# A change to a kernel

A Trainium2 kernel in Tile for eight cores. Each change is traced through the code before it is run; then its result is given, and at the end why.

## The inputs

From the reference program:

~~~python
D_MODEL = 1024
BATCH = 1
SEQ = 1024
DEPTH = 2
N_A = DEPTH // 2
N_B = DEPTH - N_A
N_META = 16
A_EXPAND = 128
A_HEADS = D_MODEL // A_EXPAND
A_DV = D_MODEL // A_HEADS
A_CHUNK = 64
B_HEADS = 16
B_HDIM = D_MODEL // B_HEADS
Q_BLOCK = 128
FG_BIAS_INIT = 2.0
D_FF = ((8 * D_MODEL // 3 + 63) // 64) * 64
CONV_W = 3
EPS = 1e-6
kernel_name = "yoco_hgrn2_fox_hybrid"
_drawn_inputs = setup_float32
def setup_float32(seed: int = 0) -> dict:
    key = jax.random.key(0)
    ks = jax.random.split(key, 16)
    D = D_MODEL
    def nrm(k, shape, scale):
        return jax.random.normal(k, shape, jnp.float32) * scale
    return {
        "x": nrm(ks[0], (BATCH, SEQ, D), 1.0),
        "meta_tokens": nrm(ks[1], (N_META, D), 1.0),
        "norm_gains": 1.0 + nrm(ks[2], (DEPTH, 4, D), 0.05),
        "a_w_in": nrm(ks[3], (N_A, D, 4 * D), D ** -0.5),
        "a_lb_logits": nrm(ks[4], (N_A + 1, D), 0.1),
        "a_head_norm": 1.0 + nrm(ks[5], (N_A, D), 0.05),
        "a_w_out": nrm(ks[6], (N_A, D, D), D ** -0.5),
        "kv_norm": 1.0 + nrm(ks[7], (D,), 0.05),
        "kv_w": nrm(ks[8], (D, 2 * D + B_HEADS), D ** -0.5),
        "fg_b": FG_BIAS_INIT + nrm(ks[9], (B_HEADS,), 0.1),
        "b_w_q": nrm(ks[10], (N_B, D, D), D ** -0.5),
        "b_w_out": nrm(ks[11], (N_B, D, D), D ** -0.5),
        "ffn_w_up": nrm(ks[12], (DEPTH, D, 2 * D_FF), D ** -0.5),
        "ffn_conv": nrm(ks[13], (DEPTH, CONV_W, 2 * D_FF), CONV_W ** -0.5),
        "ffn_w_down": nrm(ks[14], (DEPTH, D_FF, D), D_FF ** -0.5),
    }
def setup_float32(seed=0):
    import zlib
    import numpy as np
    out = dict(_drawn_inputs(seed))
    spreads = {}
    factors = {}
    for name, (base, spread) in spreads.items():
        noise = np.random.default_rng([zlib.crc32(name.encode()), seed]).standard_normal(out[name].shape)
        drawn = base * np.exp(spread * noise) if base else spread * noise
        out[name] = __import__('jax').numpy.asarray(drawn.astype(out[name].dtype))
    for name, factor in factors.items():
        out[name] = (out[name] * factor).astype(out[name].dtype)
    return out
def setup_inputs():
    return {k: jnp.asarray(v).astype(jnp.bfloat16) for k, v in setup_float32(0).items()}
~~~

## The kernel

This version passes the check below. Parts that the changes do not touch are left out, as marked.

~~~python
from concourse import mybir
import concourse.bass as bass
AF = mybir.ActivationFunctionType
OP = mybir.AluOpType
BF = mybir.dt.bfloat16
F32 = mybir.dt.float32
GROUPS = [list(range(8))]
EPS = 1e-6
NEG = -1e30
MT = (128, 128, 88)
NTOK = (66, 64)
OFF = (2, 0)
def input_shard_spec():
    c8 = ("core_a", "core_b", "hbm")
    return {
        "meta_tokens": (c8, None),
        "a_lb_logits": (None, c8),
        "a_head_norm": (None, c8),
        "fg_b": (c8,),
        "b_w_q": (None, None, c8),
    }
class PE:
    def __init__(self, eng):
        self.eng, self.last = eng, None
    def matmul(self, *a, **k):
        self.last = self.eng.matmul(*a, **k)
        return self.last
    def transpose(self, *a, **k):
        self.last = self.eng.transpose(*a, **k)
        return self.last
def kernel(tc, ins, outs):
    nc = tc.nc
    V, S, P, T, SY = nc.vector, nc.scalar, nc.gpsimd, PE(nc.tensor), nc.sync
# ... lines 34 to 37 left out
    with es:
# ... lines 39 to 41 left out
        wk = es.enter_context(tc.sbuf_pool(name="wk", bufs=2))
        pbig = es.enter_context(tc.psum_pool(name="pbig", bufs=2))
        psm = es.enter_context(tc.psum_pool(name="psm", bufs=4))
        def big():
            return pbig.tile([128, 1024], F32, name="big", tag="big")
        def sm():
            return psm.tile([128, 512], F32, name="sm", tag="sm")
        def smb():
            return psm.tile([128, 1024], BF, name="smb", tag="sm")
        xr = []
        for w in range(2):
            t = wk.tile([128, 1056], BF, name="xr%d" % w, tag="mg%d" % w, bufs=1)[:, 0:1024]
            if w == 0:
                S.dma_start(out=t[0:2, :], in_=ins["meta_tokens"][:, :])
            SY.dma_start(out=t[OFF[w]:NTOK[w], :], in_=ins["x"][0, bass.ds(pid * 64 + 512 * w, 64), :])
            xr.append(t)
        pend = []
        def pump(n):
            for _ in range(min(n, len(pend))):
                d = pend.pop(0)[1]()
                if T.last is not None:
                    tc.add_manual_dep(d.ins, T.last.ins.name, mybir.DependencyInfo(mybir.DependencyClass.Sync, mybir.DependencyReason.DATA), reason="paced weight load")
        def load_cols(dst, src2d, c0, n):
            return SY.dma_start(out=dst, in_=src2d[:, bass.ds(c0, n)].rearrange("(k p) n -> p k n", p=128))
        w_in = wts.tile([128, 8, 512], BF, name="w_in", tag="w_qkv")
        for j in (1, 3, 0, 2):
            load_cols(w_in[:, :, j * 128:(j + 1) * 128], ins["a_w_in"][0], pid * 128 + 1024 * j, 128)
        def load_wo(name, src):
            t = wts.tile([128, 8, 1024], BF, name=name, tag="w_o")
            for q in range(4):
                pend.append(lambda q=q: SY.dma_start(out=t[:, 2 * q:2 * q + 2, :], in_=src[256 * q:256 * q + 256, :].rearrange("(k p) n -> p k n", p=128)))
            return t
        def load_up(l):
            t = wts.tile([128, 8, 728], BF, name="w_up%d" % l, tag="w_up")
            V.memset(t[:, :, 688:728], 0.0)
            for half in range(2):
                for q in range(2):
                    pend.append(lambda half=half, q=q: SY.dma_start(out=t[:, 4 * q:4 * q + 4, 344 * half:344 * half + 344],
                                in_=ins["ffn_w_up"][l, 512 * q:512 * q + 512, bass.ds(pid * 344 + 2752 * half, 344)].rearrange("(k p) n -> p k n", p=128)))
            return t
        def load_down(l):
            t = wts.tile([128, 8, 3, 1024], BF, name="w_dn%d" % l, tag="w_dn")
            src = ins["ffn_w_down"][l].rearrange("(s q) n -> q s n", q=344)
            for hh in range(4):
                for j in range(3):
                    pend.append(lambda j=j, hh=hh: SY.dma_start(out=t[0:MT[j], 2 * hh:2 * hh + 2, j, :], in_=src[128 * j:128 * j + MT[j], 2 * hh:2 * hh + 2, :]))
            return t
        def load_kvq():
            t = wts.tile([128, 8, 386], BF, name="w_kvq", tag="w_qkv2")
            pend.append(lambda: SY.dma_start(out=t[:, :, 0:128], in_=ins["b_w_q"][0].rearrange("(k p) n -> p k n", p=128)))
            pend.append(lambda: load_cols(t[:, :, 128:256], ins["kv_w"], pid * 128, 128))
            pend.append(lambda: load_cols(t[:, :, 256:384], ins["kv_w"], pid * 128 + 1024, 128))
            pend.append(lambda: load_cols(t[:, :, 384:386], ins["kv_w"], pid * 2 + 2048, 2))
            return t
        rows = wk.tile([128, 528], BF, name="rows", tag="ba0_0", bufs=1)[:, 0:128]
        rows2 = wk.tile([128, 514], BF, name="rows2", tag="ct1", bufs=4)[:, 0:128]
        V.memset(rows[:], 0.0)
        V.memset(rows2[:], 0.0)
        S.dma_start(out=rows[0:64, :], in_=ins["norm_gains"][:, :, :].rearrange("l i (k c) -> (l i k) c", c=128))
        S.dma_start(out=rows[64:72, :], in_=ins["kv_norm"][:].rearrange("(k c) -> k c", c=128))
        S.dma_start(out=rows[72:74, :], in_=ins["a_lb_logits"][:, :])
        S.dma_start(out=rows[74:75, :], in_=ins["a_head_norm"][:, :])
        fgb = cst.tile([128, 2], BF, name="fgb")
        onesB = cst.tile([128, 128], BF, name="onesB")
        V.memset(onesB[:], 1.0)
        onesF = cst.tile([128, 128], F32, name="onesF")
        V.memset(onesF[:], 1.0)
        identF = cst.tile([128, 128], F32, name="identF")
        P.affine_select(out=identF[:], in_=onesF[:], pattern=[[-1, 128]], compare_op=OP.is_equal, fill=0.0, base=0, channel_multiplier=1)
        identB = cst.tile([128, 128], BF, name="identB")
        P.affine_select(out=identB[:], in_=onesB[:], pattern=[[-1, 128]], compare_op=OP.is_equal, fill=0.0, base=0, channel_multiplier=1)
        nhalf = cst.tile([128, 1], F32, name="nhalf")
        V.memset(nhalf[:], -0.5)
        epsc = cst.tile([128, 1], F32, name="epsc")
        V.memset(epsc[:], EPS)
        onec = cst.tile([128, 1], F32, name="onec")
        V.memset(onec[:], 1.0)
        maskA = cst.tile([128, 4, 128], BF, name="maskA")
        mscan = cst.tile([128, 528], BF, name="mscan")
        triU = cst.tile([128, 128], F32, name="triU")
        mS = cst.tile([128, 128], BF, name="mS")
        mT = cst.tile([128, 128], BF, name="mT")
        cols = cst.tile([128, 128], F32, name="cols")
        cols2 = cst.tile([128, 128], F32, name="cols2")
        lbt = cst.tile([128, 8], F32, name="lbt")
        c1, c1n, c1m, hg = lbt[:, 2:3], lbt[:, 3:4], lbt[:, 4:5], lbt[:, 5:6]
        fgf = cst.tile([128, 2], F32, name="fgf")
        def gcol(l, i, k):
            r = (l * 4 + i) * 8 + k
            return cols[:, r:r + 1]
        def convcol(l, tap, half, j):
            r = half * 18 + j * 6 + l * 3 + tap
            return cols2[:MT[j], r:r + 1]
        def consts1():
# ... lines 136 to 149 left out
            V.memset(mscan[:, 512:513], 0.0)
            for w in range(2):
                V.memset(fS[w][:, :, 2, :], 0.0)
            V.memset(S_f[0][:], 0.0)
        def consts2():
            for half in range(2):
                for j in range(3):
                    r0 = half * 18 + j * 6
                    SY.dma_start(out=rows2[r0:r0 + 6, 0:MT[j]], in_=ins["ffn_conv"][:, :, bass.ds(pid * 344 + (2752 * half + 128 * j), MT[j])].rearrange("l c n -> (l c) n"))
            SY.dma_start(out=fgb[:], in_=ins["fg_b"][:].partition_broadcast(128))
        def consts3():
            ps = smb()
            T.transpose(ps[:, 0:128], rows2[:], identB[:])
            V.tensor_copy(out=cols2[:], in_=ps[:, 0:128])
            V.tensor_scalar(out=cols2[:, 18:36], in0=cols2[:, 18:36], scalar1=0.5, scalar2=None, op0=OP.mult)
            V.tensor_copy(out=fgf[:], in_=fgb[:])
            P.affine_select(out=triU[:], in_=onesF[:], pattern=[[1, 128]], compare_op=OP.is_ge, fill=0.0, base=0, channel_multiplier=-1)
            V.memset(mS[:], 0.0)
            V.memset(mT[:], 0.0)
            P.affine_select(out=mS[:], in_=mS[:], pattern=[[-1, 128]], compare_op=OP.is_ge, fill=NEG, base=0, channel_multiplier=1)
            P.affine_select(out=mT[:], in_=mT[:], pattern=[[1, 128]], compare_op=OP.is_ge, fill=NEG, base=0, channel_multiplier=-1)
        h = [act.tile([128, 8, NTOK[w]], F32, name="h%d" % w) for w in range(2)]
        hss = [act.tile([128, 1], F32, name="hss%d" % w) for w in range(2)]
        hbs = {}
        xa = [act.tile([128, 8, 8, NTOK[w]], BF, name="xa%d" % w, tag="xa%d" % w) for w in range(2)]
        oS = [act.tile([128, 8, NTOK[w]], BF, name="oS%d" % w) for w in range(2)]
        oR = [act.tile([128, 8, NTOK[w]], BF, name="oR%d" % w) for w in range(2)]
        fS = [act.tile([128, 8, 3, NTOK[w]], BF, name="fS%d" % w) for w in range(2)]
        fR = [act.tile([128, 8, 3, NTOK[w]], BF, name="fR%d" % w) for w in range(2)]
        S_f = [act.tile([128, 128], F32, name="S_f%d" % i) for i in range(2)]
        def gather(dst, src, pat, w):
            with tc.collective(replica_groups=GROUPS, shared_outs=[dst], sems=1, stream="w%d" % w) as cc:
                (recv,) = cc.sems
                inc = cc.remote_dma_broadcast_einops(dst, src, remote_sem=recv, repeat=pat)
                cc.wait_inc(recv, inc, acquire=[dst])
        def alltoall(dst, src, pat, w):
            with tc.collective(replica_groups=GROUPS, shared_outs=[dst], sems=1, stream="w%d" % w) as cc:
                (recv,) = cc.sems
                inc = cc.remote_dma_broadcast_einops(dst, src, remote_sem=recv, rearrange=pat)
                cc.wait_inc(recv, inc, acquire=[dst])
        def colsum(dst, sq):
            for k in range(8):
                T.matmul(dst, lhsT=sq[:, k, :], rhs=onesB[:, 0:1], start=(k == 0), stop=(k == 7))
        def rsqrt(w, name, ms):
            n = NTOK[w]
            r = wk.tile([128, 1], F32, name="%s%d" % (name, w), bufs=2)
            P.tensor_tensor(out=r[:n, :], in0=ms, in1=nhalf[:n, :], op=OP.pow)
            return r
        def spread(w, r):
            n = NTOK[w]
            p = sm()
            T.matmul(p[:, 0:n], lhsT=r[:n, :].to_broadcast([n, 128]), rhs=identF[:n, 0:n], start=True, stop=True)
            return p[:, 0:n]
        def kbc(r, n):
            return r.unsqueeze(1).to_broadcast([128, 8, n])
        def sq_tile(w):
            return wk.tile([128, 8, 66], BF, name="sqn%d" % w, tag="sqn%d" % w, bufs=1)[:, :, 0:NTOK[w]]
        def mg_tile(w):
            return wk.tile([128, 8, 66], F32, name="mg%d" % w, tag="mg%d" % w, bufs=1)[:, :, 0:NTOK[w]]
        def send(w, src, r):
            n = NTOK[w]
            xh = wk.tile([128, 528], BF, name="xh%d" % w, tag="xh%d" % w, bufs=1)[:, 0:8 * n].rearrange("p (k n) -> p k n", n=n)
            V.tensor_tensor(out=xh, in0=src, in1=kbc(r, n), op=OP.mult)
            gather(xa[w][:], xh, "R p k f -> S p R k f", w)
        def mix_norm(w, mm, per, cost, l, i, g2, last=False):
            n = NTOK[w]
            sq, mg = sq_tile(w), mg_tile(w)
            both = wk.tile([128, 1056], BF, name="both%d" % w, tag="fa%d_0" % w, bufs=1)
            mm2, hm = (both[:, 528 * x:528 * x + 8 * n].rearrange("p (k n) -> p k n", n=n) for x in range(2))
            g0 = (l * 4 + i) * 8
            for m0 in range(0, 8, per):
                mp = sm()
                for m in range(m0, m0 + per):
                    mm(m, mp[:, (m - m0) * n:(m - m0 + 1) * n])
                    if m % 2:
                        pump(1)
                v = mp[:, 0:per * n].rearrange("p (k n) -> p k n", n=n)
                ks = slice(m0, m0 + per)
                S.activation(out=sq[:, ks, :], in_=v, func=AF.Square)
                V.tensor_tensor(out=mg[:, ks, :], in0=v, in1=cols[:, g0 + m0:g0 + m0 + per].unsqueeze(2).to_broadcast([128, per, n]), op=OP.mult)
                if not last:
                    S.activation(out=mm2[:, ks, :], in_=mg[:, ks, :], func=AF.Square)
                    V.tensor_tensor(out=hm[:, ks, :], in0=mg[:, ks, :], in1=h[w][:, ks, :], op=OP.mult)
                yield cost, 0.8 if m0 + per == 8 else 0.0
            p1 = sm()
            colsum(p1[:n, 0:1], sq)
            ms = wk.tile([128, 1], F32, name="ms%d" % w, bufs=2)
            V.tensor_scalar(out=ms[:n, :], in0=p1[:n, 0:1], scalar1=1.0 / 1024, scalar2=EPS, op0=OP.mult, op1=OP.add)
            r1 = rsqrt(w, "r1_", ms[:n, :])
            if not last:
                p2 = sm()
                colsum(p2[:n, 0:1], mm2)
                colsum(p2[:n, 1:2], hm)
                u = wk.tile([128, 1], F32, name="u%d" % w, bufs=2)[:n, :]
                V.tensor_scalar(out=u, in0=p2[:n, 0:1], scalar1=r1[:n, :], scalar2=None, op0=OP.mult)
                V.scalar_tensor_tensor(out=u, in0=p2[:n, 1:2], scalar=2.0, in1=u, op0=OP.mult, op1=OP.add)
                V.tensor_scalar(out=u, in0=u, scalar1=r1[:n, :], scalar2=1.0 / 1024, op0=OP.mult, op1=OP.mult)
                V.tensor_scalar(out=hss[w][:n, :], in0=u, scalar1=hss[w][:n, :], scalar2=EPS, op0=OP.add, op1=OP.max)
                r2 = rsqrt(w, "r2_", hss[w][:n, :])
                yield 1.0, 0.6
            else:
                yield 0.4, 1.2
            b1 = spread(w, r1)
            V.tensor_tensor(out=mg, in0=mg, in1=kbc(b1, n), op=OP.mult)
            if last:
                hb = wk.tile([128, 528], BF, name="hb", tag="xh%d" % w, bufs=1)[:, 0:512].rearrange("p (k n) -> p k n", n=64)
                V.tensor_tensor(out=hb, in0=real(h[w], w), in1=real(mg, w), op=OP.add)
                hbs[w] = hb
                yield 0.3, 1.6
                return
            V.tensor_tensor(out=h[w][:], in0=h[w][:], in1=mg, op=OP.add)
            src = h[w][:]
            if g2 is not None:
                src = mg
                V.tensor_tensor(out=src, in0=h[w][:], in1=cols[:, g2:g2 + 8].unsqueeze(2).to_broadcast([128, 8, n]), op=OP.mult)
            yield 0.3, 1.2
            send(w, src, spread(w, r2))
            yield 0.3, 6.0
        def real(ap3, w):
            return ap3[:, :, OFF[w]:OFF[w] + 64]
        def stage0(w):
# ... lines 271 to 284 left out
            yield 0.3, 5.0
        def fold(wt, n0, n1, g0):
            for k in range(8):
                V.tensor_scalar(out=wt[:, k, n0:n1], in0=wt[:, k, n0:n1], scalar1=cols[:, g0 + k:g0 + k + 1], scalar2=None, op0=OP.mult)
        def proj(w, wt, c0, m, pt):
            for k in range(8):
                T.matmul(pt[:m, 0:512], lhsT=wt[:, k, c0:c0 + m], rhs=xa[w][:, :, k, OFF[w]:OFF[w] + 64], start=(k == 0), stop=(k == 7))
                if w == 0:
                    T.matmul(pt[:m, 512:528], lhsT=wt[:, k, c0:c0 + m], rhs=xa[0][:, :, k, 0:2], start=(k == 0), stop=(k == 7))
                if k in (3, 7):
                    pump(1)
        def natural(pv, offs, w, wt, a, b, off_m, xm):
            for j in range(4):
                for k in range(8):
                    for e in range(2):
                        T.matmul(pv[64 * e:64 * e + 64, offs[j]:offs[j] + b - a], lhsT=xa[w][:, 2 * j + e, k, OFF[w]:OFF[w] + 64], rhs=wt[:, k, a:b],
                                 start=(k == 0), stop=(k == 7), skip_group_check=True)
            if w == 0:
                for k in range(8):
                    T.matmul(pv[0:16, off_m:off_m + b - a], lhsT=xm[:, k, :], rhs=wt[:, k, a:b], start=(k == 0), stop=(k == 7), skip_group_check=True)
        def meta_cols():
            xm = wk.tile([128, 8, 16], BF, name="xm", bufs=1)
            V.tensor_copy(out=xm[:].rearrange("p k (r t) -> p k r t", t=2), in_=xa[0][:, :, :, 0:2].rearrange("p r k t -> p k r t"))
            return xm
        Sb = {}
        state = {"s": 0}
        def stageA(w):
            W = 528 if w == 0 else 512
            fa = [wk.tile([128, 528], F32, name="fa%d_%d" % (w, i), tag="fa%d_%d" % (w, i), bufs=1) for i in range(4)]
            ba = [wk.tile([128, 528], BF, name="ba%d_%d" % (w, i), tag="ba%d_%d" % (w, i), bufs=1) for i in range(5)]
            pf = big()
            proj(w, w_in, 128, 128, pf)
            lf, kk, b, eb = fa
            S.activation(out=lf[:, :W], in_=pf[:, :W], func=AF.Tanh, scale=0.5)
            V.tensor_scalar(out=kk[:, :W], in0=lf[:, :W], scalar1=c1n, scalar2=c1, op0=OP.mult, op1=OP.add)
            yield 2.3, 0
            pg = big()
            proj(w, w_in, 384, 128, pg)
            sg = ba[0]
            S.activation(out=sg[:, :W], in_=pg[:, :W], func=AF.Tanh, scale=0.5)
            S.preload_act_table_set("natural_log_exp_and_others")
            S.activation(out=lf[:, :W], in_=lf[:, :W], func=AF.Ln, scale=c1, bias=c1m)
            V.tensor_tensor_scan(out=b[:, :W], data0=mscan[:, :W], data1=lf[:, :W], initial=0.0, op0=OP.mult, op1=OP.add)
            V.scalar_tensor_tensor(out=sg[:, :W], in0=sg[:, :W], scalar=1.0, in1=pg[:, :W], op0=OP.add, op1=OP.mult)
            S.activation(out=eb[:, :W], in_=b[:, :W], func=AF.Exp)
            S.activation(out=b[:, :W], in_=b[:, :W], func=AF.Exp, scale=-1.0)
            yield 2.3, 0
            pq = big()
            proj(w, w_in, 0, 128, pq)
            qi, ki, ko = ba[1:4]
            V.tensor_tensor(out=kk[:, :W], in0=kk[:, :W], in1=b[:, :W], op=OP.mult)
            dec = eb[:, 63:512:64]
            V.tensor_tensor(out=ko[:, 0:512].rearrange("p (c t) -> p c t", t=64), in0=kk[:, 0:512].rearrange("p (c t) -> p c t", t=64),
                            in1=dec.unsqueeze(2).to_broadcast([128, 8, 64]), op=OP.mult)
# ... lines 339 to 345 left out
            vn = wk.tile([128, 640], BF, name="vn%d" % w, tag="vn%d" % w, bufs=1)
            S.activation(out=vn[:, 0:512], in_=pv[:, 0:512], func=AF.Copy)
            if w == 0:
                S.activation(out=vn[0:16, 512:640], in_=pv[0:16, 512:640], func=AF.Copy)
            yield 2.3, 2.0
            pk = smb()
            for j in range(4):
                T.transpose(pk[:, j * 128:(j + 1) * 128], ko[:, j * 128:(j + 1) * 128], identB[:])
            if w == 0:
                T.transpose(pk[0:16, 512:640], ko[:, 512:528], identB[:])
            kn = wk.tile([128, 640], BF, name="kn%d" % w, tag="kn%d" % w, bufs=1)
            V.tensor_copy(out=kn[:, 0:512], in_=pk[:, 0:512])
            if w == 0:
                V.tensor_copy(out=kn[0:16, 512:640], in_=pk[0:16, 512:640])
            pa = big()
            for j in range(4):
                T.matmul(pa[:, j * 128:(j + 1) * 128], lhsT=ki[:, j * 128:(j + 1) * 128], rhs=qi[:, j * 128:(j + 1) * 128], start=True, stop=True)
            if w == 0:
                T.matmul(pa[0:16, 512:528], lhsT=ki[:, 512:528], rhs=qi[:, 512:528], start=True, stop=True)
            am = ba[4]
            V.tensor_tensor(out=am[:, 0:512], in0=pa[:, 0:512], in1=maskA[:].rearrange("p j c -> p (j c)"), op=OP.mult)
            if w == 0:
                V.tensor_tensor(out=am[0:16, 512:528], in0=pa[0:16, 512:528], in1=maskA[0:16, 0, 0:16], op=OP.mult)
            yield 0.9, 1.0
            while w == 1 and "next" not in Sb:
                yield None
            Sw = wk.tile([128, 9, 128], BF, name="Sw%d" % w, tag="Sw%d" % w, bufs=1)
            def step(pd, c0, decay, slot):
                s_in, s_out = S_f[state["s"]], S_f[1 - state["s"]]
                V.scalar_tensor_tensor(out=s_out[:], in0=s_in[:], scalar=decay, in1=pd[:, c0:c0 + 128], op0=OP.mult, op1=OP.add)
                state["s"] = 1 - state["s"]
                if slot is not None:
                    P.tensor_copy(out=slot, in_=s_out[:])
            start = Sb.get("next")
            if w == 0:
                pd = sm()
                T.matmul(pd[:, 0:128], lhsT=kn[0:16, 512:640], rhs=vn[0:16, 512:640], start=True, stop=True)
                step(pd, 0, eb[:, 527:528], Sw[:, 0, :])
                start = Sw[:, 0, :]
            pd = big()
            for c in range(8):
                j, e = c // 2, c % 2
                sl = slice(64 * e, 64 * e + 64)
                T.matmul(pd[:, e * 512 + j * 128:e * 512 + (j + 1) * 128], lhsT=kn[sl, j * 128:(j + 1) * 128], rhs=vn[sl, j * 128:(j + 1) * 128], start=True, stop=True)
            s_of = [start]
            for c in range(8):
                last = (w == 1 and c == 7)
                step(pd, (c % 2) * 512 + (c // 2) * 128, eb[:, 64 * c + 63:64 * c + 64], None if last else Sw[:, c + 1, :])
                s_of.append(Sw[:, c + 1, :])
            Sb["next"] = Sw[:, 8, :]
            yield 0.7, 5.0
            po = big()
            for j in range(4):
                T.matmul(po[:, j * 128:(j + 1) * 128], lhsT=vn[:, j * 128:(j + 1) * 128], rhs=am[:, j * 128:(j + 1) * 128], start=(j == 0), stop=True, skip_group_check=True)
                for e in range(2):
                    c = 2 * j + e
                    T.matmul(po[:, c * 64:(c + 1) * 64], lhsT=s_of[c], rhs=qi[:, c * 64:(c + 1) * 64], start=False, stop=True, skip_group_check=True)
            if w == 0:
                T.matmul(po[:, 512:528], lhsT=vn[0:16, 512:640], rhs=am[0:16, 512:528], start=True, stop=True)
            sqo, oz = ki, b
            S.activation(out=sqo[:, :W], in_=po[:, :W], func=AF.Square)
# ... lines 407 to 423 left out
        def stageC(w, l):
            ensure("wo%d" % l)
            wo = W_["wo%d" % l]
            def mm(m, dst):
                for r in range(8):
                    T.matmul(dst, lhsT=wo[:, r, m * 128:(m + 1) * 128], rhs=oR[w][:, r, :], start=(r == 0), stop=(r == 7))
            yield from mix_norm(w, mm, 4, 1.8, l, 1, (l * 4 + 2) * 8)
        u2 = act.tile([128, 6, 2], F32, name="u2")
        def stageD(w, l):
            ensure("wu%d" % l)
            wu = W_["wu%d" % l]
            def coef(tap, n):
                return cols2[:, l * 3 + tap:36:6].unsqueeze(2).to_broadcast([128, 6, n])
            hc = wk.tile([128, 6, 2], F32, name="hc%d" % w, bufs=1)
            if w == 0:
# ... lines 439 to 445 left out
                tm = [wk.tile([128, 6, 16], F32, name="tm%d" % i, bufs=1) for i in range(3)]
# ... lines 447 to 451 left out
            else:
                x0 = wk.tile([128, 6, 2], F32, name="x0", bufs=1)
                x1 = wk.tile([128, 6, 2], F32, name="x1", bufs=1)
# ... lines 455 to 458 left out
            for j in range(3):
                m = MT[j]
                y = []
                for half in range(2):
                    q = half * 3 + j
                    c0 = 344 * half + 128 * j
                    pu = sm()
                    for k in range(8):
                        T.matmul(pu[:m, 0:512], lhsT=wu[:, k, c0:c0 + m], rhs=xa[w][:, :, k, OFF[w]:OFF[w] + 64], start=(k == 0), stop=(k == 7))
                        if k == 7:
                            pump(1)
                    a2 = wk.tile([128, 514], BF, name="ct%d" % w, tag="ct%d" % w, bufs=4)
                    a1 = wk.tile([128, 514], BF, name="ct%d" % w, tag="ct%d" % w, bufs=4)
                    yy = wk.tile([128, 528], BF, name="yy", tag="ba%d_%d" % (w, half), bufs=1)
                    P.memset(a1[:m, 0:1], 0.0)
                    S.activation(out=a2[:m, 0:512], in_=pu[:m, 0:512], func=AF.Copy, scale=convcol(l, 2, half, j))
                    S.activation(out=a1[:m, 1:512], in_=pu[:m, 0:511], func=AF.Copy, scale=convcol(l, 1, half, j))
                    V.scalar_tensor_tensor(out=yy[:m, 2:512], in0=pu[:m, 0:510], scalar=convcol(l, 0, half, j), in1=a2[:m, 2:512], op0=OP.mult, op1=OP.add)
                    if w == 0:
                        V.tensor_copy(out=u2[:m, q, :], in_=pu[:m, 510:512])
                    V.tensor_tensor(out=yy[:m, 0:2], in0=a2[:m, 0:2], in1=hc[:m, q, :], op=OP.add)
                    V.tensor_tensor(out=yy[:m, 0:512], in0=yy[:m, 0:512], in1=a1[:m, 0:512], op=OP.add)
                    y.append(yy)
                    if half == 0:
                        yield 2.1, 0
                th = wk.tile([128, 528], BF, name="th", tag="ba%d_2" % w, bufs=1)
                S.activation(out=th[:m, 0:512], in_=y[0][:m, 0:512], func=AF.Tanh, scale=0.5)
                pr = wk.tile([128, 528], BF, name="pr", tag="ba%d_3" % w, bufs=1)
                V.tensor_tensor(out=pr[:m, 0:512], in0=y[0][:m, 0:512], in1=y[1][:m, 0:512], op=OP.mult)
                V.tensor_scalar(out=th[:m, 0:512], in0=th[:m, 0:512], scalar1=1.0, scalar2=None, op0=OP.add)
                V.tensor_tensor(out=fS[w][:m, :, j, OFF[w]:OFF[w] + 64], in0=th[:m, 0:512].rearrange("p (r t) -> p r t", t=64),
                                in1=pr[:m, 0:512].rearrange("p (r t) -> p r t", t=64), op=OP.mult)
                if w == 0 and j == 0:
                    V.tensor_tensor(out=tm[2][:, :, 1:16], in0=tm[2][:, :, 1:16], in1=tm[1][:, :, 0:15], op=OP.add)
                    V.tensor_tensor(out=tm[2][:, :, 2:16], in0=tm[2][:, :, 2:16], in1=tm[0][:, :, 0:14], op=OP.add)
                    tt = wk.tile([128, 3, 16], F32, name="tt", bufs=1)
                    S.activation(out=tt[:], in_=tm[2][:, 0:3, :], func=AF.Tanh, scale=0.5)
                    V.tensor_tensor(out=tm[1][:, 0:3, :], in0=tm[2][:, 0:3, :], in1=tm[2][:, 3:6, :], op=OP.mult)
                    for jj in range(3):
# ... lines 498 to 503 left out
        def stageE(w, l):
            ensure("wd%d" % l)
            wd = W_["wd%d" % l]
            def mm(m, dst):
                for r in range(8):
                    for j in range(3):
                        T.matmul(dst, lhsT=wd[:MT[j], r, j, m * 128:(m + 1) * 128], rhs=fR[w][:MT[j], r, j, :], start=(r == 0 and j == 0), stop=(r == 7 and j == 2))
            yield from mix_norm(w, mm, 2, 1.95, l, 3, None, last=(l == 1))
        KR = (slice(0, 97), slice(0, 128))
        DR = (slice(0, 64), slice(64, 128))
        AB = (64, 0)
        qA = [[act.tile([128, 528], BF, name="qA%d%d" % (w, hh)) for hh in range(2)] for w in range(2)]
        kA = [act.tile([128, 1040], BF, name="kA%d" % hh) for hh in range(2)]
        va = act.tile([128, 9, 2, 128], BF, name="va")
        shared = {}
        lsum = act.tile([128, 12, 2], F32, name="lsum")
        m4 = [act.tile([128, 128], BF, name="m4_%d" % i) for i in range(4)]
        mrow = cst.tile([128, 1], F32, name="mrow")
        def consts4():
            P.memset(va[:], 1.0)
            caug = shared["caug"] = wk.tile([128, 9, 128], BF, name="caug", tag="Sw0", bufs=1)
# ... lines 525 to 536 left out
        def stageF(w):
            ensure("kvq")
            w_kvq = W_["kvq"]
            W = 528 if w == 0 else 512
# ... lines 541 to 543 left out
            z = wk.tile([128, 5, 2], F32, name="z%d" % w, bufs=1)
# ... lines 545 to 547 left out
            for hh in range(2):
                if w == 0:
                    V.tensor_scalar(out=z[0:16, 0, 1 - hh:2 - hh], in0=pz[0:16, 8 + hh:9 + hh], scalar1=fgf[0:16, hh:hh + 1], scalar2=None, op0=OP.add)
                V.tensor_scalar(out=z[:, r0:r0 + 4, 1 - hh:2 - hh], in0=pz[:, 0:8].rearrange("p (j c) -> p j c", c=2)[:, :, hh:hh + 1], scalar1=fgf[:, hh:hh + 1], scalar2=None, op0=OP.add)
            t0 = 1 + 4 * w
            nn = 4 + r0
            a0 = 0 if w == 0 else 5
            zn = wk.tile([128, 5, 2], F32, name="zn%d" % w, bufs=1)
            V.scalar_tensor_tensor(out=zn[:, :nn, :], in0=z[:, :nn, :], scalar=-1.0, in1=z[:, :nn, :], op0=OP.mult, op1=OP.min)
            S.preload_act_table_set("natural_log_exp_and_others")
            ez = wk.tile([128, 5, 2], F32, name="ez%d" % w, bufs=1)
            S.activation(out=ez[:, :nn, :], in_=zn[:, :nn, :], func=AF.Exp)
            lz = wk.tile([128, 5, 2], F32, name="lz%d" % w, bufs=1)
            S.activation(out=lz[:, :nn, :], in_=ez[:, :nn, :], func=AF.Ln, bias=onec[:])
            ls = wk.tile([128, 5, 2], F32, name="ls%d" % w, bufs=1)
            V.scalar_tensor_tensor(out=ls[:, :nn, :], in0=z[:, :nn, :], scalar=0.0, in1=lz[:, :nn, :], op0=OP.min, op1=OP.subtract)
            if w == 0:
                V.tensor_tensor(out=ls[:, 0, :], in0=ls[:, 0, :], in1=mrow[:].to_broadcast([128, 2]), op=OP.mult)
            for i in range(nn):
                V.tensor_tensor(out=lsum[:, a0 + i + 1, :], in0=lsum[:, a0 + i, :], in1=ls[:, i, :], op=OP.add)
            yield 2.0, 0
            pq = big()
# ... lines 570 to 597 left out
            r = wk.tile([128, 2, 5, 2], F32, name="negc%d" % w, bufs=1)
# ... lines 599 to 615 left out
        def stageG(w):
            tiles = ([-1] if w == 0 else []) + list(range(4))
            po = [wk.tile([128, 528], F32, name="po", tag="fa%d_%d" % (w, 2 + hh), bufs=1) for hh in range(2)]
            tl, tMs = {}, {}
            def geom(i):
                return (16, 512, 16, 0, 16) if i < 0 else (128, 128 * i, 16 + 512 * w + 128 * (i + 1), 16 + 512 * w + 128 * i, 128)
            def p1(i):
# ... lines 623 to 625 left out
                mx = wk.tile([128, 4], F32, name="mx%d" % w, bufs=2)
                n1 = min(nk, 1024)
                for hh in range(2):
                    K = KR[hh]
# ... lines 630 to 644 left out
            def rowmax(i):
                nq, q0, nk, d0, dn = geom(i)
                m4t = m4[2 * w + i % 2]
                pt = smb()
                T.transpose(pt[:, 0:nq], m4t[:nq, :], identB[:nq, :nq])
                V.tensor_copy(out=qA[w][0][96:97, q0:q0 + nq], in_=pt[96:97, 0:nq])
                S.activation(out=qA[w][1][32:33, q0:q0 + nq], in_=pt[32:33, 0:nq], func=AF.Copy)
            def slots(i):
                return 0 if i < 0 else 4 * w + i + 1
            def probs(i):
# ... lines 655 to 661 left out
                tM = tMs[i] = wk.tile([128, 2, 128], BF, name="tM%d" % w, bufs=2)
                S.activation(out=tM[:16, :, :nq], in_=pM[:16, 0:256].rearrange("p (h q) -> p h q", q=128)[:, :, :nq], func=AF.Exp)
                tl[i] = []
                for hh in range(2):
# ... lines 666 to 671 left out
                    pt = (wk.tile([128, 640], BF, name="pT0", tag="kn0" if hh else "vn0", bufs=1) if w == 0
                          else wk.tile([128, 1152], BF, name="pT1", tag="scr1" if hh else "Sw1", bufs=1))
                    S.activation(out=pt[:, 0:128 * ns], in_=ps[:, 0:128 * ns], func=AF.Exp)
                    tl[i].append(pt)
            def values(i):
                nq, q0, nk, d0, dn = geom(i)
                ns = slots(i)
                pv = sm()
                for hh in range(2):
                    dst = pv[:, 128 * hh:128 * hh + nq]
                    T.matmul(dst, lhsT=va[:16, 0, hh, :], rhs=tMs[i][:16, hh, :nq], start=True, stop=(ns == 0))
                    for t in range(ns):
                        T.matmul(dst, lhsT=va[:, 1 + t, hh, :], rhs=tl[i][hh][:, 128 * t:128 * t + 128], start=False, stop=(t == ns - 1))
                    V.tensor_copy(out=po[hh][:, q0:q0 + nq], in_=dst)
                pump(1)
            def cost(i, per):
                return 0.07 * per * slots(i) + 0.2
# ... lines 689 to 705 left out
            W = 528 if w == 0 else 512
            lt = wk.tile([128, 528], F32, name="lt", tag="fa%d_0" % w, bufs=1)
            rl = wk.tile([128, 528], F32, name="rl", tag="fa%d_1" % w, bufs=1)
# ... lines 709 to 717 left out
        def stageZ(w):
# ... lines 719 to 723 left out
            ob = wk.tile([128, 528], BF, name="ob", tag="sqn%d" % w, bufs=1)[:, 0:512]
            V.tensor_copy(out=ob, in_=pt[:, 0:512])
            og = act.tile([128, 8, 512], BF, name="og%d" % w, tag="xa%d" % w)
# ... lines 727 to 730 left out
        W_ = {}
        def ensure(tag):
            while any(t == tag for t, _ in pend):
                pump(1)
        def with_tag(tag, load):
            n0 = len(pend)
            W_[tag] = load()
            pend[n0:] = [(tag, f) for f in pend[n0:]]
# ... lines 739 to 742 left out
        def folded_kvq():
            ensure("kvq")
            fold(W_["kvq"], 0, 128, 32)
            fold(W_["kvq"], 128, 386, 64)
        def plan(w):
            return [("0", lambda: stage0(w), False), ("A", lambda: stageA(w), False), ("C", lambda: stageC(w, 0), False), ("D", lambda: stageD(w, 0), True),
                    ("E", lambda: stageE(w, 0), False), ("F", lambda: stageF(w), True), ("G", lambda: stageG(w), False),
                    ("c", lambda: stageC(w, 1), False), ("d", lambda: stageD(w, 1), True), ("e", lambda: stageE(w, 1), False), ("z", lambda: stageZ(w), False)]
        plans = [plan(0), plan(1)]
        after = {
# ... lines 753 to 755 left out
            (0, "D"): folded_kvq,
            (1, "C"): lambda: with_tag("wo1", lambda: load_wo("b_w_out", ins["b_w_out"][0])),
            (1, "D"): lambda: with_tag("wu1", lambda: load_up(1)),
            (1, "E"): lambda: with_tag("wd1", lambda: load_down(1)),
        }
        def first(n0, n1):
            return 1 if n1 in "CEcdez" or (n1 == "G" and n0 in "dez") else 0
        pos, cur, ready, now = [0, 0], [None, None], [0.0, 0.0], 0.0
        def order(can):
            if len(can) == 1:
                return can
            f = first(plans[0][pos[0]][0], plans[1][pos[1]][0])
            return sorted(can, key=lambda w: (max(ready[w], now), w != f))
        with tc.manual_schedule(engines={mybir.EngineType.PE}):
            while pos[0] < 11 or pos[1] < 11:
                can = []
                for w in range(2):
# ... lines 773 to 800 left out
~~~

## The check

Each version is built for the chip and then run in the instruction-level simulator with its race detector on. The run must end, and the outputs must be finite and agree with the reference within bounds. A version can fail by a data race, a semaphore race, a deadlock, NaN or inf, wrong values, a read of memory that it has not written, or a refusal by the build. The simulator fills memory that was never written with NaN and refuses most reads of bytes that still belong to an earlier tile. Tile gives a tile its slot at its first write; tiles of one tag take their slots in the order in which the code first writes them, while other ready work may be reordered; a deadlock over slots is found when the kernel is built.

## Change 1, to the kernel above

~~~diff
--- before.py
+++ after.py
@@ -48,6 +48,9 @@
             return psm.tile([128, 512], F32, name="sm", tag="sm")
         def smb():
             return psm.tile([128, 1024], BF, name="smb", tag="sm")
+        def in_order(*insts):
+            for a, b in zip(insts, insts[1:]):
+                tc.add_manual_dep(b.ins, a.ins.name, mybir.DependencyInfo(mybir.DependencyClass.NoSync, mybir.DependencyReason.SCHED_ONLY), reason="table set")
         xr = []
         for w in range(2):
             t = wk.tile([128, 1056], BF, name="xr%d" % w, tag="mg%d" % w, bufs=1)[:, 0:1024]
@@ -150,7 +153,6 @@
             V.memset(mscan[:, 512:513], 0.0)
             for w in range(2):
                 V.memset(fS[w][:, :, 2, :], 0.0)
-            V.memset(S_f[0][:], 0.0)
         def consts2():
             for half in range(2):
                 for j in range(3):
@@ -176,7 +178,6 @@
         oR = [act.tile([128, 8, NTOK[w]], BF, name="oR%d" % w) for w in range(2)]
         fS = [act.tile([128, 8, 3, NTOK[w]], BF, name="fS%d" % w) for w in range(2)]
         fR = [act.tile([128, 8, 3, NTOK[w]], BF, name="fR%d" % w) for w in range(2)]
-        S_f = [act.tile([128, 128], F32, name="S_f%d" % i) for i in range(2)]
         def gather(dst, src, pat, w):
             with tc.collective(replica_groups=GROUPS, shared_outs=[dst], sems=1, stream="w%d" % w) as cc:
                 (recv,) = cc.sems
@@ -307,7 +308,6 @@
             V.tensor_copy(out=xm[:].rearrange("p k (r t) -> p k r t", t=2), in_=xa[0][:, :, :, 0:2].rearrange("p r k t -> p k r t"))
             return xm
         Sb = {}
-        state = {"s": 0}
         def stageA(w):
             W = 528 if w == 0 else 512
             fa = [wk.tile([128, 528], F32, name="fa%d_%d" % (w, i), tag="fa%d_%d" % (w, i), bufs=1) for i in range(4)]
@@ -321,11 +321,12 @@
             pg = big()
             proj(w, w_in, 384, 128, pg)
             sg = ba[0]
-            S.activation(out=sg[:, :W], in_=pg[:, :W], func=AF.Tanh, scale=0.5)
-            S.preload_act_table_set("natural_log_exp_and_others")
-            S.activation(out=lf[:, :W], in_=lf[:, :W], func=AF.Ln, scale=c1, bias=c1m)
+            tg = S.activation(out=sg[:, :W], in_=pg[:, :W], func=AF.Tanh, scale=0.5)
+            pre = S.preload_act_table_set("natural_log_exp_and_others")
+            lg = S.activation(out=lf[:, :W], in_=lf[:, :W], func=AF.Ln, scale=c1, bias=c1m)
+            in_order(tg, pre, lg)
+            V.scalar_tensor_tensor(out=sg[:, :W], in0=sg[:, :W], scalar=1.0, in1=pg[:, :W], op0=OP.add, op1=OP.mult)
             V.tensor_tensor_scan(out=b[:, :W], data0=mscan[:, :W], data1=lf[:, :W], initial=0.0, op0=OP.mult, op1=OP.add)
-            V.scalar_tensor_tensor(out=sg[:, :W], in0=sg[:, :W], scalar=1.0, in1=pg[:, :W], op0=OP.add, op1=OP.mult)
             S.activation(out=eb[:, :W], in_=b[:, :W], func=AF.Exp)
             S.activation(out=b[:, :W], in_=b[:, :W], func=AF.Exp, scale=-1.0)
             yield 2.3, 0
@@ -369,31 +370,30 @@
             yield 0.9, 1.0
             while w == 1 and "next" not in Sb:
                 yield None
-            Sw = wk.tile([128, 9, 128], BF, name="Sw%d" % w, tag="Sw%d" % w, bufs=1)
-            def step(pd, c0, decay, slot):
-                s_in, s_out = S_f[state["s"]], S_f[1 - state["s"]]
-                V.scalar_tensor_tensor(out=s_out[:], in0=s_in[:], scalar=decay, in1=pd[:, c0:c0 + 128], op0=OP.mult, op1=OP.add)
-                state["s"] = 1 - state["s"]
-                if slot is not None:
-                    P.tensor_copy(out=slot, in_=s_out[:])
-            start = Sb.get("next")
-            if w == 0:
-                pd = sm()
-                T.matmul(pd[:, 0:128], lhsT=kn[0:16, 512:640], rhs=vn[0:16, 512:640], start=True, stop=True)
-                step(pd, 0, eb[:, 527:528], Sw[:, 0, :])
-                start = Sw[:, 0, :]
+            Sw = wk.tile([128, 1152], BF, name="Sw%d" % w, tag="Sw%d" % w, bufs=1)
+            dz = lf[:, 0:512].rearrange("p (v c) -> p v c", c=8)
+            V.memset(dz[:, :, 0:1], 0.0)
+            S.activation(out=dz[:, :, 1:8], in_=eb[:, 127:512:64].unsqueeze(1).to_broadcast([128, 64, 7]), func=AF.Copy)
+            if w == 0:
+                pm = sm()
+                T.matmul(pm[:, 0:128], lhsT=kn[0:16, 512:640], rhs=vn[0:16, 512:640], start=True, stop=True)
+                S.activation(out=Sw[:, 0:128], in_=pm[:, 0:128], func=AF.Copy)
+                s_in = Sw[:, 0:128]
+            else:
+                s_in = Sb["next"]
             pd = big()
-            for c in range(8):
-                j, e = c // 2, c % 2
-                sl = slice(64 * e, 64 * e + 64)
-                T.matmul(pd[:, e * 512 + j * 128:e * 512 + (j + 1) * 128], lhsT=kn[sl, j * 128:(j + 1) * 128], rhs=vn[sl, j * 128:(j + 1) * 128], start=True, stop=True)
-            s_of = [start]
-            for c in range(8):
-                last = (w == 1 and c == 7)
-                step(pd, (c % 2) * 512 + (c // 2) * 128, eb[:, 64 * c + 63:64 * c + 64], None if last else Sw[:, c + 1, :])
-                s_of.append(Sw[:, c + 1, :])
-            Sb["next"] = Sw[:, 8, :]
-            yield 0.7, 5.0
+            for u in range(2):
+                for c in ((0, 1, 2, 3, 4, 5, 6, 7) if u == 0 else (1, 0, 3, 2, 5, 4, 7, 6)):
+                    j, e, vh = c // 2, c % 2, (c % 2) ^ u
+                    sl = slice(64 * e, 64 * e + 64)
+                    T.matmul(pd[:, 512 * vh + c:512 * vh + 512:8], lhsT=kn[sl, j * 128:(j + 1) * 128], rhs=vn[sl, j * 128 + 64 * vh:j * 128 + 64 * vh + 64],
+                             start=True, stop=True)
+            V.scalar_tensor_tensor(out=pd[:, 0:1024:8], in0=s_in, scalar=eb[:, 63:64], in1=pd[:, 0:1024:8], op0=OP.mult, op1=OP.add)
+            for vh in range(2):
+                V.tensor_tensor_scan(out=Sw[:, 128 + 512 * vh:640 + 512 * vh], data0=lf[:, 0:512], data1=pd[:, 512 * vh:512 * vh + 512], initial=0.0, op0=OP.mult, op1=OP.add)
+            s_of = [s_in] + [Sw[:, 128 + c:1152:8] for c in range(8)]
+            Sb["next"] = s_of[8]
+            yield 0.7, 2.5
             po = big()
             for j in range(4):
                 T.matmul(po[:, j * 128:(j + 1) * 128], lhsT=vn[:, j * 128:(j + 1) * 128], rhs=am[:, j * 128:(j + 1) * 128], start=(j == 0), stop=True, skip_group_check=True)
@@ -428,6 +428,7 @@
                 for r in range(8):
                     T.matmul(dst, lhsT=wo[:, r, m * 128:(m + 1) * 128], rhs=oR[w][:, r, :], start=(r == 0), stop=(r == 7))
             yield from mix_norm(w, mm, 4, 1.8, l, 1, (l * 4 + 2) * 8)
+        shared = {}
         u2 = act.tile([128, 6, 2], F32, name="u2")
         def stageD(w, l):
             ensure("wu%d" % l)
@@ -470,24 +471,22 @@
                     a2 = wk.tile([128, 514], BF, name="ct%d" % w, tag="ct%d" % w, bufs=4)
                     a1 = wk.tile([128, 514], BF, name="ct%d" % w, tag="ct%d" % w, bufs=4)
                     yy = wk.tile([128, 528], BF, name="yy", tag="ba%d_%d" % (w, half), bufs=1)
-                    P.memset(a1[:m, 0:1], 0.0)
                     S.activation(out=a2[:m, 0:512], in_=pu[:m, 0:512], func=AF.Copy, scale=convcol(l, 2, half, j))
                     S.activation(out=a1[:m, 1:512], in_=pu[:m, 0:511], func=AF.Copy, scale=convcol(l, 1, half, j))
                     V.scalar_tensor_tensor(out=yy[:m, 2:512], in0=pu[:m, 0:510], scalar=convcol(l, 0, half, j), in1=a2[:m, 2:512], op0=OP.mult, op1=OP.add)
                     if w == 0:
                         V.tensor_copy(out=u2[:m, q, :], in_=pu[:m, 510:512])
                     V.tensor_tensor(out=yy[:m, 0:2], in0=a2[:m, 0:2], in1=hc[:m, q, :], op=OP.add)
-                    V.tensor_tensor(out=yy[:m, 0:512], in0=yy[:m, 0:512], in1=a1[:m, 0:512], op=OP.add)
+                    V.tensor_tensor(out=yy[:m, 1:512], in0=yy[:m, 1:512], in1=a1[:m, 1:512], op=OP.add)
                     y.append(yy)
                     if half == 0:
+                        th = wk.tile([128, 528], BF, name="th", tag="ba%d_2" % w, bufs=1)
+                        shared["tanh"] = S.activation(out=th[:m, 0:512], in_=yy[:m, 0:512], func=AF.Tanh, scale=0.5)
+                        V.tensor_scalar(out=th[:m, 0:512], in0=th[:m, 0:512], scalar1=1.0, scalar2=None, op0=OP.add)
+                        V.tensor_tensor(out=th[:m, 0:512], in0=th[:m, 0:512], in1=yy[:m, 0:512], op=OP.mult)
                         yield 2.1, 0
-                th = wk.tile([128, 528], BF, name="th", tag="ba%d_2" % w, bufs=1)
-                S.activation(out=th[:m, 0:512], in_=y[0][:m, 0:512], func=AF.Tanh, scale=0.5)
-                pr = wk.tile([128, 528], BF, name="pr", tag="ba%d_3" % w, bufs=1)
-                V.tensor_tensor(out=pr[:m, 0:512], in0=y[0][:m, 0:512], in1=y[1][:m, 0:512], op=OP.mult)
-                V.tensor_scalar(out=th[:m, 0:512], in0=th[:m, 0:512], scalar1=1.0, scalar2=None, op0=OP.add)
                 V.tensor_tensor(out=fS[w][:m, :, j, OFF[w]:OFF[w] + 64], in0=th[:m, 0:512].rearrange("p (r t) -> p r t", t=64),
-                                in1=pr[:m, 0:512].rearrange("p (r t) -> p r t", t=64), op=OP.mult)
+                                in1=y[1][:m, 0:512].rearrange("p (r t) -> p r t", t=64), op=OP.mult)
                 if w == 0 and j == 0:
                     V.tensor_tensor(out=tm[2][:, :, 1:16], in0=tm[2][:, :, 1:16], in1=tm[1][:, :, 0:15], op=OP.add)
                     V.tensor_tensor(out=tm[2][:, :, 2:16], in0=tm[2][:, :, 2:16], in1=tm[0][:, :, 0:14], op=OP.add)
@@ -515,7 +514,6 @@
         qA = [[act.tile([128, 528], BF, name="qA%d%d" % (w, hh)) for hh in range(2)] for w in range(2)]
         kA = [act.tile([128, 1040], BF, name="kA%d" % hh) for hh in range(2)]
         va = act.tile([128, 9, 2, 128], BF, name="va")
-        shared = {}
         lsum = act.tile([128, 12, 2], F32, name="lsum")
         m4 = [act.tile([128, 128], BF, name="m4_%d" % i) for i in range(4)]
         mrow = cst.tile([128, 1], F32, name="mrow")
@@ -554,9 +552,14 @@
             a0 = 0 if w == 0 else 5
             zn = wk.tile([128, 5, 2], F32, name="zn%d" % w, bufs=1)
             V.scalar_tensor_tensor(out=zn[:, :nn, :], in0=z[:, :nn, :], scalar=-1.0, in1=z[:, :nn, :], op0=OP.mult, op1=OP.min)
-            S.preload_act_table_set("natural_log_exp_and_others")
+            pre = None
+            if w == 0:
+                pre = S.preload_act_table_set("natural_log_exp_and_others")
+                in_order(shared["tanh"], pre)
             ez = wk.tile([128, 5, 2], F32, name="ez%d" % w, bufs=1)
-            S.activation(out=ez[:, :nn, :], in_=zn[:, :nn, :], func=AF.Exp)
+            ex = S.activation(out=ez[:, :nn, :], in_=zn[:, :nn, :], func=AF.Exp)
+            if pre is not None:
+                in_order(pre, ex)
             lz = wk.tile([128, 5, 2], F32, name="lz%d" % w, bufs=1)
             S.activation(out=lz[:, :nn, :], in_=ez[:, :nn, :], func=AF.Ln, bias=onec[:])
             ls = wk.tile([128, 5, 2], F32, name="ls%d" % w, bufs=1)
@@ -759,7 +762,7 @@
             (1, "E"): lambda: with_tag("wd1", lambda: load_down(1)),
         }
         def first(n0, n1):
-            return 1 if n1 in "CEcdez" or (n1 == "G" and n0 in "dez") else 0
+            return 1 if n1 in "CEcd" or (n1 == "G" and n0 in "dez") or (n1 == "e" and n0 != "z" and n0 != "e") else 0
         pos, cur, ready, now = [0, 0], [None, None], [0.0, 0.0], 0.0
         def order(can):
             if len(can) == 1:
~~~

### Trace

1. Hunks in order.
 - `in_order`: a helper adding NoSync edges.
 - `S_f`, its memset and `state`: removed.
 - stageA gate: edges tg→pre→lg; the `sg` multiply moves ahead of the scan.
 - stageA state: `Sw` becomes [128,1152] under the same tag; `lf` is reused as decay table `dz`; `pd` gets an interleaved (v c) layout over two banks; two scans replace eight steps; the yield changes 5.0→2.5.
 - `shared = {}`: moves before stageD.
 - stageD: the `a1` column-0 memset goes, the add starts at column 1, `th` is computed in half 0, `pr` goes.
 - stageF: preload only for w=0, with edges.
 - `first`: priorities for n1 "e" and "z" change.

2. Helper. `tc.add_manual_dep(b.ins, a.ins.name, ...)` has the argument sense of `pump`, where `d.ins` waits on `T.last`. The later instruction depends on the earlier one. tg, pre and lg are traced in that order on one engine, so no cycle forms, and NoSync suffices for queue order on ScalarE, which the Trainium skill's PSUM page calls strict FIFO. Whether `preload_act_table_set` returns an object with `.ins` is not printed; small residual doubt.

3. Moved multiply. `sg` is read and rewritten after its Tanh, with `pg` still live. The scan needs `lf` and `mscan` only. The swap shares no written bytes.

4. Decay table. `dz = lf[:, 0:512]` viewed [128,64,8], flat index 8v+c. Column c=0 gets 0.0. `eb[:, 127:512:64]` names 127, 191, ..., 511: seven values, chunk ends 64c+63 for c=1..7, matching `dz[:, :, 1:8]`. All 512 floats are written. Does anything still need the logs in `lf`? The printed reader is the first scan, which precedes in program order, and Tile tracks the write-after-read. Part of stageA is left out (339 to 345, 407 to 423); no printed line reads the logs in `lf` again.

5. pd columns. The target `pd[:, 512*vh+c:512*vh+512:8]` has 64 columns per matmul. rhs is `vn[sl, j*128+64*vh : +64]`, 64 wide; lhsT is 64 partitions by 128. For c=0, u=0: vh=0, columns 0,8,...,504. For c=3, u=0: e=1, vh=1, columns 515,...,1019. For u=1, c=6: vh=1, columns 518,...,1022. Over both passes every c meets both vh, so 16×64=1024 columns are written once. Each output stays in one bank. Each `start=True` clears bits over the bank but not data, so earlier columns survive; nothing accumulates.

6. Do two row tiles meet in one bank? e selects partitions 0 to 63 or 64 to 127, that is, row tile 0 or 64. Before, e and bank coincided. Now in u=0 e=0 goes to bank 0 and e=1 to bank 1; in u=1 they swap. Tile gives two TensorE instructions only queue order, and the skill's PSUM page says different row tiles must not access a bank at once. At the seam the order is c=6 (row 0, bank 0), c=7 (row 64, bank 1), c=1 (row 64, bank 0), c=0 (row 0, bank 1). c=1 uses the row groups of c=7, so it cannot stream beside it, and c=7 starts after c=6. The TensorE page states matmuls are monotone in start and end, so c=6 ends no later than c=7. By then bank 0 has no row-0 writer streaming. c=0 starts after c=1, which follows c=7, the last row-64 writer of bank 1. Had u=1 begun with c=0, c=7 and c=0 would have been neighbours in bank 1 with different row tiles; the order (1,0,3,2,...) avoids that. Within each pass neighbours use different banks. The seam is covered by row-group occupancy and ordered starts, not by a semaphore; a detector demanding an explicit order could object.

7. Seed. `V.scalar_tensor_tensor(out=pd[:, 0:1024:8], in0=s_in, scalar=eb[:, 63:64], in1=pd[...])`: 128 columns, 0,...,1016, index v=0..127. One tensor input is PSUM, the other SBUF; output is 4-byte; exact in-place. For w=0, `s_in` is `Sw[:, 0:128]`, the meta outer product: the old step multiplied a zero state by decay and added the same product. For w=1, `Sb["next"]` is `Sw[:, 135:1152:8]` of w=0, and the `while` yield holds w=1 until it exists.

8. Scan. For vh=0, element 8v: 0·previous + pd, a reset onto the seeded chunk-0 state. Element 8v+3: state·decay3 + pd. Element 8v+7 is the state after chunk 7. vh=1 does v=64..127 into columns 640 to 1151. Operands are fp32 SBUF and fp32 PSUM; output is bf16 SBUF. VectorE computes in fp32 internally, and the old slots were bf16 too; the only new rounding is the state carried from meta into chunk 0 and from w=0 into w=1. That is a few rounding units. Could the builder refuse a bf16 scan output as low-precision accumulation? The Trainium skill does not say; a residual risk.

9. Consumers. `s_of[c]` for c≥1 is `Sw[:, 128+c-1:1152:8]`, 128 columns, last 1016+128+c-1 ≤ 1151. For w=1 columns 0 to 127 of its `Sw` are unwritten, but `s_of[0]` is the w=0 tile, so they are not read. An LDWEIGHTS with step 8 is legal. `caug` shares tag Sw0; the last reader of Sw0 is still w=1's stageA, traced in code order, and the release waits for it.

10. PSUM slots. `pm` takes one sm slot, `pd` one big slot, as before, each with readers that need no later PE work. The PE order holds no new dependence.

11. stageD columns. `a1` is written at 1:512 and now read at 1:512 only. `yy[:, 0:2]` = a2+hc, 2:512 from the earlier fused op, then 1:512 adds `a1`. Column 0 formerly added zero. No unwritten byte is read.

12. `th`. Tag ba_2, one buffer. For j=1 the first write must wait for the `fS` multiply of j=0, traced earlier, with no dependence on the new tile. (tanh+1)·y0·y1 equals the old product up to rounding order; the 0.5 sits in `cols2[:, 18:36]`, untouched. Lines 498 to 503 are left out.

13. stageF preload. `shared["tanh"]` is set in stageD, which precedes F for w=0; the Tanh found there was traced earlier, whichever window. No cycle. For w=1 no preload is given; the printed Tanh calls in stageD likewise have none, and the skill's ScalarE page says a back-end pass loads a set before every activation that needs one.

14. `first` only orders choices in the trace, at late stages of window 1. `wd1` is registered after (1,"E"), which lies before n1 can be "e", so `W_` keys exist. PSUM slots follow trace order.

15. Weighing. No certain fault was met. The riskiest new access is the swapped-bank second pass of `pd`; it is closed by `(1, 0, 3, 2, 5, 4, 7, 6)`, which starts on the row tile that c=7 used, together with in-order matmul start and end. Remaining doubts are a strict row-tile check, then a builder check on the bf16 scan. The forecast is a pass.

Verdict before the run: it passes the check (chance of passing: 73 in 100).

### Result

The version failed with a data race.

~~~text
concourse.bass_interp.WorkerRaceCondition: Worker process crashed during simulation: 1 (exit code 1), 3 (exit code 1), 4 (exit code 1), 5 (exit code 1), 6 (exit code 1), 7 (exit code 1), 8 (exit code 1)
Worker 1 raised bass_rust.PsumBankConflict: PSUM bank conflict (core 0): PE WRITE(big_526) and the earlier PE WRITE(big_526) both use PSUM bank 0, partitions 0-31, and nothing orders them: the earlier instruction is PE instruction #376 and engine PE is only synchronized with PE instructions through #344. PSUM collision: two Tensor Engine matmuls from different row tiles (stationary operands at SBUF partitions 0 and 64, tiling mode 64x128) write the same PSUM bank quadrant (partitions 0-127 and 0-127) without ordering. The PE array runs different row tiles of one tiling mode concurrently; on tr [cut]
Prior Instruction I-533 :  PE Matmult out=[dt.float32@big_526_set+6:[[1024, 128], [8, 64]]] in=[dt.bfloat16@vn0_456_set+384:[[640, 64], [1, 64]], dt.bfloat16@kn0_489_set+384:[[640, 64], [1, 128]]] start_tensor_calc=True stop_tensor_calc=True tile_size=(64, 128) tile_position=(0, 0) ldweights=False  layer=timed_kernel/A_0
Current Instruction I-535 :  PE Matmult out=[dt.float32@big_526_set+1:[[1024, 128], [8, 64]]] in=[dt.bfloat16@vn0_456_set+40960:[[640, 64], [1, 64]], dt.bfloat16@kn0_489_set+40960:[[640, 64], [1, 128]]] start_tensor_calc=True stop_tensor_calc=True tile_size=(64, 128) tile_position=(64, 0) ldweights=False  layer=timed_kernel/A_0
Prior Instruction Traceback:
File "kernel.py", line 789, in kernel
r = next(cur[w], 0)
File "kernel.py", line 389, in stageA
T.matmul(pd[:, 512 * vh + c:512 * vh + 512:8], lhsT=kn[sl, j * 128:(j + 1) * 128], rhs=vn[sl, j * 128 + 64 * vh:j * 128 + 64 * vh + 64],
File "kernel.py", line 26, in matmul
self.last = self.eng.matmul(*a, **k)
~~~

## Trying a fix

Step 6 names this pair. Prior I-533, PE instruction #376, is c=6 (pd+6, row tile 0); current I-535 is c=1 (pd+1, row tile 64), both bank 0. PE is synchronized only through #344: start order is no completion wait. A Vector access between the passes supplies one.

~~~diff
--- before.py
+++ after.py
@@ -384,10 +384,10 @@
             pd = big()
             for u in range(2):
-                for c in ((0, 1, 2, 3, 4, 5, 6, 7) if u == 0 else (1, 0, 3, 2, 5, 4, 7, 6)):
+                for c in range(7, -1, -1):
                     j, e, vh = c // 2, c % 2, (c % 2) ^ u
                     sl = slice(64 * e, 64 * e + 64)
                     T.matmul(pd[:, 512 * vh + c:512 * vh + 512:8], lhsT=kn[sl, j * 128:(j + 1) * 128], rhs=vn[sl, j * 128 + 64 * vh:j * 128 + 64 * vh + 64],
                              start=True, stop=True)
-            V.scalar_tensor_tensor(out=pd[:, 0:1024:8], in0=s_in, scalar=eb[:, 63:64], in1=pd[:, 0:1024:8], op0=OP.mult, op1=OP.add)
+                V.scalar_tensor_tensor(out=pd[:, 512 * u:512 * u + 512:8], in0=s_in[:, 64 * u:64 * u + 64], scalar=eb[:, 63:64], in1=pd[:, 512 * u:512 * u + 512:8], op0=OP.mult, op1=OP.add)
             for vh in range(2):
                 V.tensor_tensor_scan(out=Sw[:, 128 + 512 * vh:640 + 512 * vh], data0=lf[:, 0:512], data1=pd[:, 512 * vh:512 * vh + 512], initial=0.0, op0=OP.mult, op1=OP.add)
~~~

Descending order ends pass 0 with c=0, whose columns the first half-seed reads; it waits for all eight matmuls. Pass 1 opens with c=7 in bank 0, which waits for that Vector write by bank tracking, and the queue carries this to bank 1. Each half is seeded once, over 64 columns. The start flags keep the data. Risks are a tracker that sees disjoint columns as independent, or a hidden later fault; both seem smaller than the case for passing. Chance of passing: 82 in 100.

The patched version passed the check.

The run confirms that a Vector write between the passes orders the row tiles in both banks; it was not run on a chip. It does not test the descending order apart from the split seed. By the code the pass must end in bank 0 for this seed to cover both banks: in ascending order its last matmul in bank 0 would be c=6, and c=7 in bank 1 would lie outside the wait. The patch cures the fault and keeps the layout and both scans. It gives up the unbroken run of 16 matmuls and adds one Vector instruction.

## Why change 1 failed

The rule is in the message and in the Trainium skill's PSUM page: different row tiles may not access one bank at the same time, and software must synchronize them. Different columns give no protection. Before the change, `e * 512` tied each row tile to its own bank.

Chip harm for this pair is unclear (not run): the skill's page measures collisions of two row tiles as error 1004 or silently wrong sums.

The trace in hindsight. Step 6 went wrong. It listed the very pair and closed it with "c=1 uses the row groups of c=7, so it cannot stream beside it". Monotone ends show that c=6 finishes no later than c=7; they do not show that either has finished before c=1 starts. The skill's TensorE page has the drain of one matmul overlap the fill of the next. So "By then bank 0 has no row-0 writer streaming" was not shown, and step 15 repeated the error when it called the access closed by "in-order matmul start and end".

The same step cited the rule that different row tiles must not access a bank at once, then accepted an inferred order in place of an explicit one, although it noted that "a detector demanding an explicit order could object".

The mirrored pair c=7 and c=0 in bank 1 had no order either; the message does not name it. The Vector write between the passes of the patched version serves both banks: it waits for c=0, the last matmul of pass 0, and every matmul of pass 1 is queued behind c=7, which waits for that write.

The bf16 scan output doubted in step 8 remains in the patched version and was not refused.

To carry over. When a change lets matmuls of one tiling mode with stationary operands at different start partitions write the same PSUM bank quadrant, look for an explicit synchronization between them; queue order, disjoint columns or an intervening matmul on another bank does not supply it.
